# Two-layer transformer block stack with sparse, cross attention and MLP

A Trainium2 kernel in Tile, and a series of changes to it. Each change is traced through the code, then its result is given.

The kernel streams its large weights through `raw` tiles and splits each unit into high and low float32r halves, and `mm3` forms most projections from three matmul passes over those halves. Activations live twice: `self.xtok` holds the residual by token, and `self.xhi` and `self.xlo` hold its transposed split for the matmuls. Attention and layer-norm steps wait in two first-in queues, `self.side`, which `tick` drains between matmul passes and which `need` and `flush` force. Large tiles share the 12 slots of tag `pg`, smaller ones the six of `hp`, and four PSUM tags have two banks each. Dependences tracked on the tiles' bytes order the engines.

## The inputs

The reference program's inputs, by name, type and shape:

~~~text
x: float32 [1, 256, 1024]
mem: float32 [1, 256, 1024]
w_in: float32 [2, 1024, 2620]
cmp_pe: float32 [2, 2, 32, 64]
cmp_w1: float32 [2, 2, 2048, 128]
cmp_w2: float32 [2, 2, 128, 64]
t5_table: float32 [32, 8]
mla_q_norm: float32 [2, 384]
mla_w_uq: float32 [2, 384, 384]
mla_kv_norm: float32 [2, 128]
mla_w_ukv: float32 [2, 128, 512]
fox_b_f: float32 [2, 4]
w_gate: float32 [2, 1024, 3072]
w_br_nsa: float32 [2, 512, 1024]
w_br_mla: float32 [2, 256, 1024]
w_br_fox: float32 [2, 256, 1024]
w_mix_out: float32 [2, 1024, 1024]
xa_w_q: float32 [2, 1024, 256]
xa_w_kv: float32 [2, 1024, 512]
xa_w_o: float32 [2, 256, 1024]
mlp_w_up: float32 [2, 1024, 4096]
mlp_w_down: float32 [2, 4096, 1024]
ln_g: float32 [2, 3, 1024]
ln_b: float32 [2, 3, 1024]
~~~

## The kernel

This version passes the check below. Parts that the changes do not touch are left out, as marked.

~~~python
import math
from collections import deque
from contextlib import ExitStack
import numpy as np
import concourse.bass as bass
import concourse.tile as tile
from concourse import mybir
F32 = mybir.dt.float32
F32R = mybir.dt.float32r
AF = mybir.ActivationFunctionType
OP = mybir.AluOpType
AX = mybir.AxisListType
PSUM = bass.MemoryType.PSUM
S = 256
D = 1024
L = 2
P = 128
KT = D // P
NFF = 32
NEG = -1e30
ALPHA = (2 * L) ** 0.25
ROOT = 32.0
SPL = 512
RAW = 5
WP = 6
NSIDE = 2
XW = 1.0
WN = 2.0
WF = 1.5
WARM = 10
LNW = 1
NP = 8
TICK = 1.0
AHEAD = 4
AHEAD_PAGED = 4
LOADS = 4
RW = 528
RW0 = 271
WW = 400
SIZES = (512, 128, 128, 128, 128, 128, 128, 24, 384, 128, 32, 256, 256, 256, 4)
OFF = np.concatenate([[0], np.cumsum(SIZES)])
(C_NQ, C_KC, C_VC, C_KS, C_VS, C_KW, C_VW, C_GATE, C_CQ, C_CKV, C_KR, C_FQ, C_FK, C_FV, C_FF) = [int(o) for o in OFF[:-1]]
def stream_groups():
    per = [("t1", 2), ("t1", 2), ("misc", 1), ("fq", 2), ("fk", 2), ("t2", 2), ("t2", 2), ("uq", 2),
           ("nq", 2), ("nq", 2), ("ncv", 2), ("nk", 2), ("w1", 2), ("w1", 2)]
    for j in range(4):
        per += [("gmf", 2), ("gmf", 2), ("brmf", 1)]
    per += [("gn", 2)] * 4 + [("brn", 2)] * 2
    per += [("mix", 2)] * 2 + [("mem", 2)] + [("mix", 2)] * 2
    per += [("xk", 2), ("xq", 2), ("xv", 2), ("xo", 2)]
    per += [("ut", 2), ("ut", 2)]
    for p in range(2, 16):
        per += [("up", 2), ("dn", 2)]
    per += [("dn", 2)] * 2
    return per
def f_units(w, cols):
    k = w.shape[0] // P
    out = []
    for c in cols:
        sub = w[:, c] if not isinstance(c, slice) else w[:, c]
        out.append(sub.reshape(k, P, P).transpose(1, 0, 2).reshape(P, k * P))
    return out
def t_units(w, per):
    k = w.shape[0] // P
    a = w.reshape(k // per, per, P, w.shape[1]).transpose(0, 2, 1, 3)
    return [u.reshape(P, -1) for u in a]
def layer_units(w, l):
    win = w["w_in"][l]
    rng = np.arange
    u = {}
    u["t1"] = t_units(win[:, C_CQ:C_CQ + 512], 2)
    u["fq"] = f_units(win, [slice(C_FQ + 128 * i, C_FQ + 128 * i + 128) for i in range(2)])
    u["fk"] = f_units(win, [slice(C_FK + 128 * i, C_FK + 128 * i + 128) for i in range(2)])
    u["t2"] = t_units(np.concatenate([win[:, C_VS:C_VS + 128], win[:, C_VW:C_VW + 128], win[:, C_FV:C_FV + 256]], 1), 2)
    misc = np.zeros((D, P), np.float32)
# ... lines 76 to 79 left out
    misc[:, 112:128] = win[:, C_KR:C_KR + 16]
    u["misc"] = f_units(misc, [slice(0, 128)])
    uq = w["mla_w_uq"][l].reshape(3, P, 4, 96).transpose(1, 0, 2, 3)
    uqx = np.concatenate([uq, uq[..., 80:96], uq[..., 64:80]], -1).reshape(P, 1536)
# ... lines 84 to 86 left out
    u["nq"] = f_units(win, [np.concatenate([C_NQ + 64 * j + rng(64), C_NQ + 64 * (4 + j) + rng(64)]) for j in range(4)])
    u["nk"] = f_units(win, [slice(C_KS, C_KS + 128), slice(C_KW, C_KW + 128)])
    u["ncv"] = f_units(win, [slice(C_KC, C_KC + 128), slice(C_VC, C_VC + 128)])
    w1 = w["cmp_w1"][l].reshape(2, 4, 4, P, P).transpose(1, 3, 2, 0, 4)
    u["w1"] = [v.reshape(P, 1024) for v in w1]
    u["mem"] = list(w["mem"][0].T.reshape(2, 4, P, S).transpose(0, 2, 1, 3).reshape(2, P, 1024))
    wg = w["w_gate"][l]
    g = [f_units(wg, [slice(b * D + 128 * j, b * D + 128 * j + 128) for j in range(8)]) for b in range(3)]
    u["gn"] = g[0]
    u["gmf"] = [x for j in range(8) for x in (g[1][j], g[2][j])]
# ... lines 97 to 104 left out
    wkv = w["xa_w_kv"][l]
    u["xk"] = f_units(wkv, [slice(0, 128), slice(128, 256)])
    u["xv"] = t_units(wkv[:, 256:], 4)
    u["xq"] = t_units(w["xa_w_q"][l], 4)
    u["xo"] = t_units(w["xa_w_o"][l], 1)
    u["ut"] = t_units(w["mlp_w_up"][l][:, :512], 2)
    u["up"] = f_units(w["mlp_w_up"][l], [slice(128 * j, 128 * j + 128) for j in range(4, NFF)])
    u["dn"] = t_units(w["mlp_w_down"][l], 1)
    return u
def lay_out(inputs):
    w = {k: np.asarray(v) for k, v in inputs.items()}
    stream = []
    for l in range(L):
        u = {k: list(v) for k, v in layer_units(w, l).items()}
        for name, n in stream_groups():
            stream += [u[name].pop(0).ravel() for _ in range(n)]
        assert all(not v for v in u.values())
    a = {"wst": np.concatenate(stream)}
    x = w["x"][0]
# ... lines 124 to 161 left out
K_ID, K_TRI, K_MASK, K_VAL, K_BD, K_END = 0, 128, 384, 640, 642, 646
class Halves:
    def __init__(self, tiles):
        self.tiles = tiles
    def __getitem__(self, i):
        return self.tiles[i[1] // 4][:, i[1] % 4, i[2]]
def r(ap):
    return ap.bitcast(F32)
class Side:
    def __init__(self):
        self.steps, self.since = deque(), 0
    def add(self, fn, wait=1, tag=None):
        self.steps.append((fn, wait, tag))
    def tick(self):
        self.since += 1.0
        while self.steps and self.since >= self.steps[0][1]:
            self.since = min(self.since - self.steps[0][1], 0.99)
            self.steps.popleft()[0]()
    def step(self):
        self.since = 0.0
        self.steps.popleft()[0]()
    def flush(self):
        while self.steps:
            self.step()
    def need(self, tag):
        while any(t == tag for _, _, t in self.steps):
            self.step()
class Kernel:
    def __init__(self, tc, a, out, scratch):
        self.tc, self.nc, self.a, self.out, self.scr = tc, tc.nc, a, out, scratch
        self.groups = [(l, n, k) for l in range(L) for n, k in stream_groups()]
        self.offs = np.concatenate([[0], np.cumsum([k for _, _, k in self.groups])])
        self.units = [(i, k) for i, (_, _, n) in enumerate(self.groups) for k in range(n)]
        self.raws, self.halves = {}, {}
        self.gi = self.next_load = self.next_piece = 0
        self.mv = {}
        self.side, self.work = [Side() for _ in range(NSIDE)], 0.0
    def load_to(self, u):
        src = self.a["wst"]
        while self.next_load <= min(u, len(self.units) - 1):
            t = self.raw.tile([P, 1024], F32, name="raw", tag="raw")
            n = 512 if self.next_load == 0 else 1024
            for c in range(0, 1024, n):
                self.nc.sync.dma_start(t[:, c:c + n], bass.AP(
                    tensor=src.tensor, offset=src.offset + self.next_load * P * 1024 + c, ap=[[1024, P], [1, n]]))
            self.raws[self.next_load] = t
            self.next_load += 1
    def split_piece(self):
# ... lines 210 to 212 left out
        if c == 0:
            if self.paged(u):
                self.halves[u] = (self.page([P, 1024], F32R, "phi"), self.page([P, 1024], F32R, "plo"))
            else:
                self.halves[u] = tuple(self.wp.tile([P, 1024], F32R, name=n, tag=n) for n in ("whi", "wlo"))
# ... lines 218 to 221 left out
    def paged(self, u):
        return self.groups[self.units[u][0]][1] in self.IN_PAGES
    def pump(self):
        u = self.next_piece // (1024 // SPL)
        if u >= len(self.units):
            return
        used = self.offs[self.gi]
        ahead = sum(not self.paged(v) for v in range(used, u))
        if u - used < AHEAD_PAGED and (self.paged(u) or ahead < AHEAD):
            self.split_piece()
        self.load_to(self.next_piece // (1024 // SPL) + LOADS)
    IN_PAGES = ("ut", "t1", "mem")
    def take(self, name):
        i = self.gi
        assert self.groups[i][1] == name, (self.groups[i], name)
        a, b = int(self.offs[i]), int(self.offs[i + 1])
        self.load_to(b - 1 + LOADS)
        while self.next_piece < b * (1024 // SPL):
            self.split_piece()
        self.gi += 1
        res = [self.halves.pop(u) for u in range(a, b)]
        if name == "mem":
            res = [tuple(v.rearrange("p (k t) -> p k t", k=4) for v in u) for u in res]
        return res
    def tick(self, us):
        self.work += us
        while self.work >= TICK:
            self.work -= TICK
            for q in self.side:
                q.tick()
            self.pump()
    def flush(self, n=None):
        for q in self.side if n is None else [self.side[n]]:
            q.flush()
    def bank(self, tag, shape):
        return self.ps.tile(shape, F32, name=tag, tag=tag)
    def mm3(self, out, pairs, first=True, last=True):
        mm = self.nc.tensor.matmul
        n = len(pairs)
        for ps, (i, j) in enumerate(((0, 0), (1, 0), (0, 1))):
            for k, (a, b) in enumerate(pairs):
                mm(out, a[i], b[j], start=first and ps == 0 and k == 0,
                   stop=last and ps == 2 and k == n - 1)
            self.tick(n * out.shape[-1] / 2400)
    def f_tile(self, out, unit, xT, kt=KT, off=0, cols=P):
        self.mm3(out, [(tuple(u[:, off + k * P:off + k * P + cols] for u in unit),
                        tuple(x[:, k, :] for x in xT)) for k in range(kt)])
    def f_pair(self, name, xT):
        ps = self.bank("mm", [P, 2, S])
        for i, u in enumerate(self.take(name)):
            self.f_tile(ps[:, i, :], u, xT)
        return ps
    def to_hilo(self, hi, lo, src, scale=None):
        nc = self.nc
        if scale is None:
            nc.scalar.activation(hi, src, AF.Copy)
            nc.vector.tensor_sub(lo, src, r(hi))
        else:
            nc.scalar.activation(hi, src, AF.Copy, scale=scale)
            nc.vector.scalar_tensor_tensor(lo, src, scale, r(hi), op0=OP.mult, op1=OP.subtract)
    def page(self, shape, dt, name):
        return self.pg.tile(shape, dt, name=name, tag="pg")
    def half(self, shape, dt, name):
        return self.pg.tile(shape, dt, name=name, tag="hp", bufs=self.NHALF)
    NPAGE = 12
    NHALF = 6
    def first_loads(self):
        nc, c, a = self.nc, self.consts, self.a
        zero = self.half([P, 512], mybir.dt.bfloat16, "zero")
        nc.vector.memset(zero, 0.0)
        ps = self.bank("S", [P, 512])
        for _ in range(WARM):
            nc.tensor.matmul(ps, zero[:, 0:P], zero, start=True, stop=True)
        self.xhi = c.tile([P, KT, S], F32R, name="xhi")
        self.xlo = c.tile([P, KT, S], F32R, name="xlo")
        for i in range(4):
            xt = self.half([P, 2, S], F32, "xt")
            nc.sync.dma_start(xt, a["xT"][:, 2 * i:2 * i + 2, :])
            if i % 2 == 0:
                self.load_to(i + 1)
            ks = slice(2 * i, 2 * i + 2)
            self.to_hilo(self.xhi[:, ks, :], self.xlo[:, ks, :], xt)
            if i % 2 == 0:
                for _ in range(2 * 1024 // SPL):
                    self.split_piece()
        self.mhalf = c.tile([P, 1], F32, name="mhalf")
        nc.vector.memset(self.mhalf, -0.5)
        self.load_to(6)
        self.cst = c.tile([P, K_END], F32, name="cst")
# ... lines 311 to 314 left out
        self.rope_k = c.tile([P, S], F32, name="ropek")
        nc.sync.dma_start(self.rope_k, bass.AP(tensor=a["rope"].tensor, offset=a["rope"].offset, ap=[[0, 2], [S, 64], [1, S]]))
    def bias_tables(self):
        nc, c, a = self.nc, self.consts, self.a
        oh = self.page([33, RW], F32, "oh")
        nc.sync.dma_start(oh, a["oh"])
        t5 = c.tile([33, 8], F32, name="t5")
        nc.sync.dma_start(t5[0:32], a["t5"])
        nc.vector.memset(t5[32:33], NEG)
        rs = self.page([8, RW], F32, "rs")
        for i in range(2):
            ps = self.bank("S", [P, 512])
            nc.tensor.matmul(ps[0:8, 0:264], t5, oh[:, 264 * i:264 * i + 264], start=True, stop=True)
            nc.scalar.activation(rs[:, 264 * i:264 * i + 264], ps[0:8, 0:264], AF.Copy)
        nc.sync.dma_start(self.scr, rs)
    def bias_tables2(self):
        nc, c, a = self.nc, self.consts, self.a
        self.biasq = c.tile([P, 8, S], F32, name="biasq")
        self.biasc = c.tile([P, 2, 8, 16], F32, name="biasc")
        for q in range(4):
            wk = self.page([P, 2, WW], F32, "wskew")
            nc.sync.dma_start(wk, bass.AP(tensor=self.scr.tensor, offset=self.scr.offset + 2 * q * RW,
                                          ap=[[1, P], [RW, 2], [1, WW]]))
            def back(first, *ap):
                return bass.AP(tensor=wk.tensor, offset=wk.offset + first, ap=[list(wk.ap[0])] + [list(v) for v in ap])
            nc.scalar.activation(self.biasq[:, 2 * q:2 * q + 2, :], back(RW0 + P, [WW, 2], [-1, S]), AF.Copy)
            for qb in range(2):
                nc.scalar.activation(self.biasc[:, qb, 2 * q:2 * q + 2, :], back(RW0 - 31 + P * qb, [WW, 2], [-16, 16]), AF.Copy)
        self.xtok = c.tile([P, 2, D], F32, name="xtok")
        nc.sync.dma_start(self.xtok, a["xtok"])
    def layer_consts(self, l):
        nc, a, s = self.nc, self.a, self.small
        self.nrm = s.tile([P, 4], F32, name="nrm", tag="nrm")
        nc.sync.dma_start(self.nrm, a["nrm"][l])
        self.bf = s.tile([P, 4], F32, name="bfox", tag="bfox")
        b = a["bf"]
        nc.sync.dma_start(self.bf, bass.AP(tensor=b.tensor, offset=b.offset + 4 * l, ap=[[0, P], [1, 4]]))
        self.pe = s.tile([P, 2, 2, 16], F32, name="pe", tag="pe")
        nc.sync.dma_start(self.pe, a["pe"][l])
        self.w2 = s.tile([P, 192], F32, name="w2", tag="w2")
        nc.sync.dma_start(self.w2, a["w2"][l])
    def ln_consts(self, l, i):
        nc = self.nc
        res = []
        for n in ("lng", "lnb"):
            t = self.page([P, D], F32, n)
            s = self.a[n]
            nc.sync.dma_start(t, bass.AP(tensor=s.tensor, offset=s.offset + (3 * l + i) * D, ap=[[0, P], [1, D]]))
            res.append(t)
        return res
    def ln_part(self, tb, i, ac, square=True):
        nc = self.nc
        if i == 0:
            self.mv[tb] = self.small.tile([P, 12], F32, name="mv", tag="mv", bufs=2)
        mv = self.mv[tb]
        xs = self.xtok[:, tb, 512 * i:512 * i + 512]
        nc.vector.scalar_tensor_tensor(xs, xs, ALPHA, ac, op0=OP.mult, op1=OP.add, accum_out=mv[:, i:i + 1])
        if square:
            self.ln_square(tb, i)
    def ln_square(self, tb, i):
        nc, mv = self.nc, self.mv[tb]
        xs = self.xtok[:, tb, 512 * i:512 * i + 512]
        if i == 0:
            for c, k in ((4, -2.0 / (D * ROOT)), (5, 1.0 / D), (6, -1.0 / D)):
                nc.gpsimd.tensor_scalar(mv[:, c:c + 1], mv[:, 0:1], k, None, op0=OP.mult)
        sq = self.half([P, 512], F32, "lnsq")
        nc.scalar.activation(sq, xs, AF.Square, bias=mv[:, 4:5], scale=1.0 / ROOT, accum_out=mv[:, 2 + i:3 + i])
        if i == 0:
            nc.gpsimd.tensor_scalar(mv[:, 7:8], mv[:, 2:3], 1e-5, None, op0=OP.add)
    def layer_norm(self, tb, gb, final=False):
        nc = self.nc
        x, mv = self.xtok[:, tb, :], self.mv[tb]
        col = [mv[:, i:i + 1] for i in range(12)]
        st = {}
        def stats():
            z = st["z"] = self.page([P, D], F32, "lnz")
            nc.gpsimd.tensor_scalar(col[8], col[1], -1.0 / D, col[5], op0=OP.mult, op1=OP.add)
            nc.gpsimd.tensor_scalar(col[9], col[8], col[8], col[7], op0=OP.mult, op1=OP.subtract)
            nc.gpsimd.tensor_tensor(col[10], col[3], col[9], op=OP.subtract)
            nc.gpsimd.tensor_tensor(col[11], col[10], self.mhalf, op=OP.pow)
            nc.vector.tensor_scalar(col[6], col[1], -1.0 / D, col[6], op0=OP.mult, op1=OP.add)
            for i in range(2):
                c = slice(512 * i, 512 * i + 512)
                nc.vector.scalar_tensor_tensor(z[:, c], x[:, c], col[6], gb[0][:, c], op0=OP.add, op1=OP.mult)
        def result(i):
            c = slice(512 * i, 512 * i + 512)
            nc.vector.scalar_tensor_tensor(x[:, c], st["z"][:, c], col[11], gb[1][:, c], op0=OP.mult, op1=OP.add)
            if final:
                nc.sync.dma_start(self.out[tb * P:(tb + 1) * P, c], x[:, c])
                return
            ps = self.bank("T", [P, 4, P])
            for k in range(4):
                nc.tensor.transpose(ps[:, k, :], x[:, 512 * i + k * P:512 * i + (k + 1) * P], self.ident)
            ds = (slice(None), slice(4 * i, 4 * i + 4), slice(tb * P, (tb + 1) * P))
            self.to_hilo(self.xhi[ds], self.xlo[ds], ps)
        tag = ("ln", tb)
        self.side[1].add(stats, 0, tag)
        self.side[1].add(lambda: result(0), LNW, tag)
        self.side[1].add(lambda: result(1), 1, tag)
        self.side[1].tick()
    def ln_done(self, tb):
        self.side[1].need(("ln", tb))
    def probs(self, p_ap, s_ap, bias, sums, nmax):
        nc = self.nc
        t = self.sp.tile([P, 256], F32, name="sb", tag="sb")
        n = s_ap.shape[-1]
        nc.vector.tensor_tensor_reduce(out=t[:, :n], in0=s_ap, in1=bias, scale=-1.0, scalar=3e38,
                                       op0=OP.add, op1=OP.min, accum_out=nmax)
        nc.scalar.activation(p_ap, t[:, :n], AF.Exp, bias=nmax, scale=-1.0, accum_out=sums)
    def attend(self, qk, bias, v, kbs, done, apart=False):
        nc = self.nc
        nk = P * len(kbs)
        pts, pTs, st = [], [], {}
        def logits(j):
            if j == 0:
                st["sm"] = self.small.tile([P, 4], F32, name="sm", tag="sm", bufs=4)
                st["nm"] = self.small.tile([P, 4], F32, name="nm", tag="nm", bufs=4)
            sm, nm = st["sm"], st["nm"]
            ps = self.bank("S", [P, 2, S])
            pt = self.pp.tile([P, 2, S], F32, name="P", tag="P", bufs=NP)
            for i in range(2):
                qk(ps[:, i, :nk], 2 * i + j)
            if bias is None:
                nc.vector.tensor_reduce(out=nm[:, 2 * j:2 * j + 2], in_=ps[:, :, :nk], axis=AX.X, op=OP.max, negate=True)
            for i in range(2):
                c = 2 * j + i
                if bias is None:
                    nc.scalar.activation(pt[:, i, :nk], ps[:, i, :nk], AF.Exp, bias=nm[:, c:c + 1],
                                         accum_out=sm[:, c:c + 1])
                else:
                    self.probs(pt[:, i, :nk], ps[:, i, :nk], bias(2 * i + j), sm[:, c:c + 1], nm[:, c:c + 1])
            pts.append(pt)
            rc = self.small.tile([P, 2], F32, name="rc", tag="rc", bufs=4)
            nc.vector.reciprocal(rc, sm[:, 2 * j:2 * j + 2])
            for i in range(2):
                pa = pt[:, i, :nk]
                nc.vector.tensor_scalar(pa, pa, rc[:, i:i + 1], None, op0=OP.mult)
        def turn(kb):
            tp = self.bank("T", [P, 4, P])
            for h in range(4):
                nc.tensor.transpose(tp[:, h, :], pts[h % 2][:, h // 2, kb * P:(kb + 1) * P], self.ident)
            pT = self.pp.tile([P, 4, P], F32, name="PT", tag="PT")
            nc.scalar.activation(pT, tp, AF.Copy)
            pTs.append(pT)
        def values(pairs):
            o = self.bank("O", [P, len(pairs), P])
            for i, k in enumerate(pairs):
                for h in (2 * k, 2 * k + 1):
                    for kb in kbs:
                        nc.tensor.matmul(o[64 * (h % 2):64 * (h % 2) + 64, i, :], v(kb, h), pTs[kb][:, h, :],
                                         start=kb == kbs[0], stop=kb == kbs[-1])
            done(o, slice(pairs[0], pairs[-1] + 1))
        return ([lambda j=j: logits(j) for j in range(2)],
                [lambda kb=kb: turn(kb) for kb in kbs] + [lambda p=p: values(p) for p in (((0,), (1,)) if apart else ((0, 1),))])
    def chain(self, units, q=0, wait=1.0):
        late = []
        for first, second in units + [([], [])]:
            n = max(len(first), len(late))
            for i in range(n):
                for steps in (first, late):
                    if i < len(steps):
                        self.side[q].add(steps[i], wait)
            late = second
    def t_chunk(self, us, acc, x, per, n, tbs=(0, 1), tb_outer=True):
        order = [(tb, k) for tb in tbs for k in range(len(us))]
        if not tb_outer:
            order.sort(key=lambda t: t[1])
        for tb, k in order:
            self.mm3(acc[tb], [(tuple(y[:, per * k + i, tb * P:(tb + 1) * P] for y in x),
                                tuple(z[:, n * i:n * i + n] for z in us[k])) for i in range(per)],
                     first=k == 0, last=k == len(us) - 1)
    def mixer(self, l):
# ... lines 487 to 490 left out
        if l == 0:
            self.t_chunk(us, acc, x, 2, 512, tb_outer=False)
        else:
            for tb in range(2):
                self.ln_done(tb)
                self.t_chunk(us, acc, x, 2, 512, tbs=[tb])
        self.layer_consts(l)
        ccn = self.page([P, 2, 512], F32, "ccn")
        ss = s.tile([P, 2, 2], F32, name="ss", tag="ss")
        rs = s.tile([P, 2, 2], F32, name="rs2", tag="rs2")
        sq = self.half([P, 512], F32, "sq")
        for tb in range(2):
            nc.scalar.activation(sq[:, :384], acc[tb][:, :384], AF.Square, scale=384.0 ** -0.5, accum_out=ss[:, tb, 0:1])
# ... lines 504 to 510 left out
        msc = self.sp.tile([P, S], F32, name="msc", tag="msc", bufs=1)
# ... lines 512 to 542 left out
        gt = s.tile([P, 2, 8, 3], F32, name="gt", tag="gt")
# ... lines 544 to 547 left out
        z = s.tile([P, 8, 8], F32, name="z", tag="z")
# ... lines 549 to 577 left out
        cq = s.tile([P, 8], F32, name="cq", tag="cq")
# ... lines 579 to 581 left out
        cr = s.tile([8, 2, P], F32, name="cr", tag="cr")
# ... lines 583 to 591 left out
        def wcol(off, n):
            return tuple(t[:, off % 1024:off % 1024 + n] for t in uu_[off // 1024])
# ... lines 594 to 619 left out
        def heads(i, q, k, v, qb):
            def qk(ps, h):
                nc.tensor.matmul(ps, q[:, h, qb * P:(qb + 1) * P], k[:, h, :ps.shape[-1]], start=True, stop=True)
            mb = self.cmask[:, P:] if qb == 0 else self.cmask
            t = slice(qb * P, (qb + 1) * P)
            return self.attend(qk, lambda h: mb, lambda kb, h: v[:, kb, 64 * h:64 * h + 64], list(range(qb + 1)),
                               lambda o, k: self.to_hilo(ofm_hi[:, i, k, t], ofm_lo[:, i, k, t], o))
        self.chain([heads(1, fq, fk, fv, qb) for qb in range(2)] + [heads(0, mq, mk, mv, qb) for qb in range(2)], wait=WF)
        ofm = (ofm_hi, ofm_lo)
        nq = [self.page([P, 2, 2, S], F32R, f"nq{i}") for i in range(2)]
# ... lines 630 to 635 left out
        def nq_of(g, j, qb):
            return nq[j // 2][:, j % 2, g, qb * P:(qb + 1) * P]
# ... lines 638 to 669 left out
        hs = s.tile([P, 4, P], F32, name="hs", tag="hs")
        nc.gpsimd.memset(hs[64:128, 3, :], 0.0)
        hh, h2, h3, h4 = [hs[0:64, k, :] for k in range(4)]
        geT = s.tile([P, 64], F32, name="geT", tag="geT")
        vbd = self.page([P, 2, 4, 2, 64], F32R, "vbd")
        pc = self.sp.tile([P, 16, 16], F32, name="pc", tag="pc", bufs=1)
        mc = s.tile([P, 16], F32, name="mc", tag="mc")
        sT = self.half([P, 2, S], F32, "sT")
        pcT = self.half([P, 2, 2, P], F32R, "pcT")
        def gelu():
            for i in range(2):
                ii = slice(32 * i, 32 * i + 32)
                nc.scalar.activation(h2[ii], ps[64 * i + 32:64 * i + 64, i, :], AF.Copy)
                nc.vector.tensor_add(hh[ii], ps[64 * i:64 * i + 32, i, :], h2[ii])
            nc.vector.tensor_mul(h2, hh, hh)
            nc.vector.tensor_scalar(h2, h2, 0.044715, 1.0, op0=OP.mult, op1=OP.add)
            nc.vector.tensor_mul(h2, h2, hh)
            nc.scalar.activation(h3, h2, AF.Tanh, scale=math.sqrt(2.0 / math.pi))
            nc.vector.scalar_tensor_tensor(h4, h3, 1.0, hh, op0=OP.add, op1=OP.mult)
        def gelu_turn():
            tp = self.bank("T", [P, P])
            nc.tensor.transpose(tp, hs[:, 3, :], self.ident)
            nc.vector.tensor_copy(geT, tp[:, 0:64])
        def cmp_keys():
            ps = self.bank("T", [P, 512])
            nc.tensor.matmul(ps[:, 0:32], self.w2[:, 0:128], geT[:, 0:32], start=True, stop=True)
            for g in range(2):
                gp = slice(64 * g, 64 * g + 64)
                src = ps[:, 16 * g:16 * g + 16]
                hi, lo = kb[:, 0, g, 48:64], kb[gp, 1, g, 48:64]
                nc.scalar.activation(hi, src, AF.Copy, scale=0.5)
                nc.vector.scalar_tensor_tensor(lo, src[gp], 0.5, r(hi[gp]), op0=OP.mult, op1=OP.subtract)
        def cmp_values():
            ps = self.bank("T", [P, 2, 64])
            bd = self.cst[:, K_BD:K_BD + 4, None].to_broadcast([P, 4, 64])
            for g in range(2):
                gdm = self.sp.tile([P, 8, 16], F32, name="sb", tag="sb")
                nc.vector.tensor_copy(gdm, geT[:, None, 32 + 16 * g:48 + 16 * g].to_broadcast([P, 8, 16]))
                nc.tensor.matmul(ps[:, g, :], gdm.rearrange("p h c -> p (h c)"), self.w2[:, 128:192], start=True, stop=True)
            for g in range(2):
                t = self.sp.tile([P, 4, 64], F32, name="sb", tag="sb")
                nc.vector.scalar_tensor_tensor(t, ps[:, g, None, :].to_broadcast([P, 4, 64]), 0.5, bd, op0=OP.mult, op1=OP.mult)
                self.to_hilo(vbd[:, g, :, 0, :], vbd[:, g, :, 1, :], t)
        def cmp_logits():
            ps = self.bank("S", [P, 2, S])
            for g in range(2):
                for z in range(2):
                    for j in range(4):
                        nc.tensor.matmul(ps[:, g, :], kb[:, z, g, 48 - 16 * j:176 - 16 * j], nq[j // 2][:, j % 2, g, :],
                                         start=z == 0 and j == 0, stop=z == 1 and j == 3)
            nc.scalar.activation(sT, ps, AF.Copy)
# ... lines 721 to 734 left out
        def cmp_turn():
            tp = self.bank("T", [P, 2, P])
            for qb in range(2):
                nc.tensor.transpose(tp[:, qb, :], pc[:, 8 * qb:8 * qb + 8, :].rearrange("p h c -> p (h c)"), self.ident)
            for g in range(2):
                a, b = slice(64 * g, 64 * g + 64), slice(64 - 64 * g, 128 - 64 * g)
                nc.scalar.activation(pcT[a, g], tp[a], AF.Copy)
                nc.vector.tensor_sub(pcT[b, g], tp[a], r(pcT[a, g]))
        for fn, wait in ((gelu, 1), (gelu_turn, 4), (cmp_keys, 1), (cmp_values, 1), (cmp_logits, 1), (cmp_probs, 2), (cmp_turn, 4)):
            self.side[1].add(fn, wait, "cmp")
        if l == 0:
            self.bias_tables2()
# ... lines 747 to 749 left out
        def nsa(qb, g):
# ... lines 751 to 753 left out
            def logits(j):
                if j == 0:
                    for n in ("sm", "nm", "rc"):
                        st[n] = s.tile([P, 4, 2], F32, name=n + "2", tag=n + "2", bufs=2)
# ... lines 758 to 760 left out
                pt = self.pp.tile([P, 2, S], F32, name="P", tag="P", bufs=NP)
# ... lines 762 to 775 left out
            def turn(b, kb):
                tp = self.bank("T", [P, 4, P])
                for j in range(4):
                    nc.tensor.transpose(tp[:, j, :], pts[j][:, b, kb * P:(kb + 1) * P], self.ident)
                ph = self.pp.tile([P, 4, P], F32R, name="PT", tag="PT")
                pl = self.pp.tile([P, 4, P], F32R, name="PL", tag="PL")
                self.to_hilo(ph, pl, tp)
                turned.append((b, kb, ph, pl))
            def values():
                b, kb, ph, pl = turned.pop(0)
                if b == 0 and kb == 0:
                    st["o"] = self.bank("O", [P, 4, P])
                o = st["o"]
                v = nv[:, kb, b, g].rearrange("p z d -> p (z d)")
                nc.tensor.matmul(o, v, ph, start=b == 0 and kb == 0, stop=False, skip_group_check=True)
                nc.tensor.matmul(o, v, pl, start=False, stop=False, skip_group_check=True)
            def step(b, kb):
                turn(b, kb)
                if len(turned) > 1:
                    values()
            def last():
                self.side[1].need("cmp")
                values()
                o = st["o"]
                for j in range(4):
                    nc.tensor.matmul(o[:, j, :], vbd[:, g, j].rearrange("p z d -> p (z d)"), pcT[:, g, qb, :],
                                     start=False, stop=True, skip_group_check=True)
                if g == 0:
                    oraws[qb] = self.half([P, 4, P], F32, "oraw")
                oraw = oraws[qb]
                ot = self.half([P, 4, P], F32, "ot")
                nc.scalar.activation(ot[gp], o[64:128], AF.Copy)
                nc.vector.tensor_add(oraw[gp], o[0:64], ot[gp])
                if g == 1:
                    qs_ = (slice(None), slice(None), slice(qb * P, (qb + 1) * P))
                    self.to_hilo(on_hi[qs_], on_lo[qs_], oraw)
            return ([lambda j=j: logits(j) for j in range(4)],
                    [lambda b=b, kb=kb: step(b, kb) for b in range(2) for kb in range(qb + 1)] + [last])
        on = (on_hi, on_lo)
        self.flush(0)
        self.chain([nsa(qb, g) for qb in range(2) for g in range(2)], wait=WN)
        ac = [self.page([P, 4, S], F32, f"ac{i}") for i in range(2)]
        for jp in range(4):
            th = []
            for i in range(2):
                ps = self.f_pair("gmf", x)
                t = self.sp.tile([P, 2, S], F32, name="tg", tag="tg", bufs=3)
                nc.scalar.activation(t, ps, AF.Tanh, scale=0.5)
                th.append(t)
            u = self.take("brmf")[0]
            for i in range(2):
# ... lines 827 to 831 left out
                t = th[i]
                nc.vector.scalar_tensor_tensor(t, t, 1.0, ps, op0=OP.add, op1=OP.mult)
                nc.vector.tensor_add(ac[j // 4][:, j % 4, :], t[:, 0, :], t[:, 1, :])
        gn = [self.page([P, 4, S], F32, f"gn{i}") for i in range(2)]
        for jp in range(4):
            nc.scalar.activation(gn[jp // 2][:, 2 * (jp % 2):2 * (jp % 2) + 2, :], self.f_pair("gn", x), AF.Tanh, scale=0.5)
        self.flush()
        mg = [[self.page([P, 4, S], F32R, f"mg{i}{k}") for i in range(2)] for k in range(2)]
        us = None
        for jp in range(4):
            if jp % 2 == 0:
                us = self.take("brn")
            u = us[jp % 2]
            ps = self.bank("mm", [P, 2, S])
            for i in range(2):
                self.f_tile(ps[:, i, :], u, on, kt=4, off=512 * i)
            sl = (slice(None), slice(2 * (jp % 2), 2 * (jp % 2) + 2), slice(None))
            g_, a_ = gn[jp // 2][sl], ac[jp // 2][sl]
            nc.vector.scalar_tensor_tensor(g_, g_, 1.0, ps, op0=OP.add, op1=OP.mult)
            nc.vector.tensor_add(g_, g_, a_)
            self.to_hilo(mg[0][jp // 2][sl], mg[1][jp // 2][sl], g_, scale=0.5)
        gb = self.ln_consts(l, 0)
        m = tuple(Halves(t) for t in mg)
        for ch in range(2):
            acc = [self.bank("S" if ch == 0 else "O", [P, 512]) for _ in range(2)]
            us = self.take("mix") + self.take("mix")
            if ch == 0:
                self.mem = self.take("mem")
                self.t_chunk(us, acc, m, 2, 512, tb_outer=False)
            for tb in range(2):
                if ch == 1:
                    self.t_chunk(us, acc, m, 2, 512, tbs=[tb])
                self.ln_part(tb, ch, acc[tb])
                if ch == 1:
                    self.layer_norm(tb, gb)
    def cross(self, l):
        nc = self.nc
        x = (self.xhi, self.xlo)
        mt = self.mem
        m = tuple(Halves([mt[0][z], mt[1][z]]) for z in range(2))
        kx = self.half([P, 2, S], F32, "kx")
        nc.scalar.activation(kx, self.f_pair("xk", m), AF.Copy)
        us = self.take("xq")
        qx = self.half([P, 2, 2, P], F32, "qx")
        vx = self.half([P, 2, 256], F32, "vx")
        heads = {}
        late = []
        pss = [self.bank("mm", [P, 256]) for _ in range(2)]
        for tb in range(2):
            self.ln_done(tb)
            self.t_chunk(us, pss, x, 4, 256, tbs=[tb])
            qt = self.half([P, 256], F32, "qt")
            nc.scalar.activation(qt, pss[tb], AF.Copy, scale=0.125)
            def turn(tb=tb, qt=qt):
                tp = self.bank("T", [P, 2, P])
                for k in range(2):
                    nc.tensor.transpose(tp[:, k, :], qt[:, k * P:(k + 1) * P], self.ident)
                nc.scalar.activation(qx[:, tb], tp, AF.Copy)
            def qk(ps, h, tb=tb):
                p = slice(64 * (h % 2), 64 * (h % 2) + 64)
                nc.tensor.matmul(ps, qx[p, tb, h // 2, :], kx[p, h // 2, :], start=True, stop=True)
            heads[tb] = self.half([P, 2, 2, P], F32R, "oxh")
            def done(o, k, tb=tb):
                self.to_hilo(heads[tb][:, 0, k], heads[tb][:, 1, k], o)
            first, second = self.attend(qk, None, lambda kb, h: vx[:, kb, 64 * h:64 * h + 64], [0, 1], done, apart=True)
            self.side[0].add(turn, XW)
            for fn in first + [] if tb == 0 else [late[0][0], first[0], late[0][1], first[1]]:
                self.side[0].add(fn, XW)
            late.append(second)
        ps = [self.bank("mm", [P, 256]) for _ in range(2)]
        us = self.take("xv")
        for tb in range(2):
            self.t_chunk(us, ps, m, 4, 256, tbs=[tb])
            nc.scalar.activation(vx[:, tb, :], ps[tb], AF.Copy)
        gb = self.ln_consts(l, 1)
        us = self.take("xo")
        self.side[0].flush()
        def out_proj(tb):
            acc = [self.bank("mm" if tb == 0 else "S", [P, 512]) for _ in range(2)]
            for k in range(2):
                for ch in range(2):
                    self.mm3(acc[ch], [(tuple(heads[tb][:, z, k, :] for z in range(2)),
                                        tuple(t[:, 512 * ch:512 * ch + 512] for t in us[k]))], first=k == 0, last=k == 1)
                    if k == 1:
                        self.ln_part(tb, ch, acc[ch], square=tb == 1)
        for fn in late[0][-2:] + late[1][:-2]:
            fn()
        out_proj(0)
        self.ln_square(0, 0)
        for fn in late[1][-2:]:
            fn()
        self.ln_square(0, 1)
        self.layer_norm(0, gb)
        out_proj(1)
        self.layer_norm(1, gb)
    def mlp(self, l):
        nc = self.nc
# ... lines 929 to 932 left out
        for p in range(2):
            hs[p] = (self.half([P, 2, S], F32R, "hh"), self.half([P, 2, S], F32R, "hl"))
        for tb in range(2):
            self.ln_done(tb)
            self.t_chunk(us, up, x, 2, 512, tbs=[tb])
            t = self.sp.tile([P, 512], F32, name="tg", tag="tg", bufs=3)
            nc.scalar.activation(t, up[tb], AF.Relu)
            nc.vector.tensor_mul(t, t, t)
            def turn(tb=tb, t=t):
                tp = self.bank("T", [P, 4, P])
                for k in range(4):
                    nc.tensor.transpose(tp[:, k, :], t[:, k * P:(k + 1) * P], self.ident)
                for p in range(2):
                    self.to_hilo(hs[p][0][:, :, tb * P:(tb + 1) * P], hs[p][1][:, :, tb * P:(tb + 1) * P], tp[:, 2 * p:2 * p + 2, :])
            self.side[0].add(turn, 2)
        acc = [[self.bank("S" if tb == 0 else "O", [P, 512]) for ch in range(2)] for tb in range(2)]
        gb = self.ln_consts(l, 2)
        def product(p, k, tb, ch, t):
            self.mm3(acc[tb][ch], [(tuple(y[:, k, tb * P:(tb + 1) * P] for y in hs[p]),
                                    tuple(v[:, 512 * ch:512 * ch + 512] for v in t))],
                     first=p == 0 and k == 0, last=p == 15 and k == 1)
        for p in range(2, 16):
            ps = self.f_pair("up", x)
            t = self.sp.tile([P, 2, S], F32, name="tg", tag="tg", bufs=3)
            nc.scalar.activation(t, ps, AF.Relu)
            nc.vector.tensor_mul(t, t, t)
            hs[p] = (self.half([P, 2, S], F32R, "hh"), self.half([P, 2, S], F32R, "hl"))
            self.to_hilo(*hs[p], t)
            if p == 2:
                self.side[0].flush()
            us = self.take("dn")
            for k in range(2):
# ... lines 965 to 968 left out
        for tb in range(2):
            for ch in range(2):
                for i in range(4):
                    product(14 + i // 2, i % 2, tb, ch, us[i])
                self.ln_part(tb, ch, acc[tb][ch])
            self.layer_norm(tb, gb, final=l == L - 1)
        if l == L - 1:
            self.flush()
    def run(self):
        tc = self.tc
        with ExitStack() as es:
            en = es.enter_context
            self.consts = en(tc.tile_pool(name="consts", bufs=1))
            self.small = en(tc.tile_pool(name="small", bufs=1))
            self.raw = en(tc.tile_pool(name="raw", bufs=RAW))
            self.wp = en(tc.tile_pool(name="wp", bufs=WP))
            self.pg = en(tc.tile_pool(name="pg", bufs=self.NPAGE))
            self.sp = en(tc.tile_pool(name="sp", bufs=3))
            self.pp = en(tc.tile_pool(name="pp", bufs=2))
            self.ps = en(tc.tile_pool(name="ps", bufs=2, space=PSUM))
# ... lines 989 to 993 left out
def build(nc, arrays):
    aps = {k: nc.dram_tensor(f"in_{k}_dram", v.shape, F32, kind="ExternalInput").ap() for k, v in arrays.items()}
    out = nc.dram_tensor("out_0_dram", (1, S, D), F32, kind="ExternalOutput").ap()
    scr = nc.dram_tensor("bias_scratch", (8, RW), F32, kind="Internal").ap()
    with tile.TileContext(nc) as tc:
        Kernel(tc, aps, out[0], scr).run()
def kernel(**inputs):
    import concourse.bacc as bacc
    from concourse.bass_utils import run_bass_kernel_spmd
    arrays = lay_out(inputs)
    nc = bacc.Bacc("TRN2", target_bir_lowering=False, num_devices=1)
    build(nc, arrays)
    res = run_bass_kernel_spmd(nc, [{f"in_{k}_dram": v for k, v in arrays.items()}], core_ids=[0])
    return res.results[0]["out_0_dram"]
~~~

## The check

Each version is built for the chip and then run in the instruction-level simulator with its race detector on. The run must end, and the outputs must be finite and agree with the reference within bounds. A version can fail by a data race (a PSUM bank conflict among them), a semaphore race, a deadlock, NaN or inf, wrong values, a read of memory that it has not written, or a refusal by the build. The simulator fills memory that was never written with NaN and refuses most reads of bytes that still belong to an earlier tile. Tile gives a tile its slot at its first write; tiles of one tag take their slots in the order in which the code first writes them, while other ready work may be reordered; a deadlock over slots is found when the kernel is built.

## Change 1, to the kernel above

~~~diff
--- before.py
+++ after.py
@@ -401,7 +401,7 @@
             nc.vector.scalar_tensor_tensor(x[:, c], st["z"][:, c], col[11], gb[1][:, c], op0=OP.mult, op1=OP.add)
             if final:
                 nc.sync.dma_start(self.out[tb * P:(tb + 1) * P, c], x[:, c])
-                return
+        def turn(i):
             ps = self.bank("T", [P, 4, P])
             for k in range(4):
                 nc.tensor.transpose(ps[:, k, :], x[:, 512 * i + k * P:512 * i + (k + 1) * P], self.ident)
~~~

The change ends `result` after the normalised half and its optional store, and puts the transposes and the `to_hilo` call into a separate inner function `turn`. Two things are to be checked: whether `result` still stores both halves of `x` to `self.out` in the final layer, and whether the steps queued under `("ln", tb)` write `self.xhi` and `self.xlo` before the code after `ln_done` reads them.

`result(i)` takes `c = slice(512 * i, 512 * i + 512)`, writes `x[:, c]`, and under `if final:` issues the `dma_start` from `x[:, c]`. The queue still holds `lambda: result(0)` and `lambda: result(1)`, and the last `mlp` ends with `self.flush()`. The body now ends at the store, so the dropped `return` had nothing left to skip. Both halves are stored.

`def turn(i):` stands at the indentation of `def result(i):`, so the bank "T", the four transposes and `self.to_hilo(self.xhi[ds], self.xlo[ds], ps)` all belong to `turn`. The three steps under `tag` are `stats`, `result(0)` and `result(1)`, and none of them calls it. `ln_done` therefore empties the tag without one write to `self.xhi` or `self.xlo`.

`cross` sets `x = (self.xhi, self.xlo)`, and `t_chunk(us, pss, x, 4, 256, tbs=[tb])` multiplies the bytes that `first_loads` split from `a["xT"]`. Cross-attention queries come from the kernel's input instead of the mixer's normalised output, in both layers. No wait is missing and nothing is unwritten; the numbers are wrong.

Verdict: it gives wrong values.

Result: the version gave wrong values.

~~~text
output 0 (1, 256, 1024): relative error 1.166e+00 (under 2e-2 is asked for); farthest at (0, 139, 834): 3.433069944381714 for -2.574065923690796
~~~

## Change 2, to the kernel above

~~~diff
--- before.py
+++ after.py
@@ -28,7 +28,7 @@
 WN = 2.0
 WF = 1.5
 WARM = 10
-LNW = 1
+LNW = 3
 NP = 8
 TICK = 1.0
 AHEAD = 4
@@ -375,33 +375,36 @@
         nc, mv = self.nc, self.mv[tb]
         xs = self.xtok[:, tb, 512 * i:512 * i + 512]
         if i == 0:
-            for c, k in ((4, -2.0 / (D * ROOT)), (5, 1.0 / D), (6, -1.0 / D)):
-                nc.gpsimd.tensor_scalar(mv[:, c:c + 1], mv[:, 0:1], k, None, op0=OP.mult)
+            nc.scalar.activation(mv[:, 4:5], mv[:, 0:1], AF.Copy, scale=-2.0 / (D * ROOT))
         sq = self.half([P, 512], F32, "lnsq")
         nc.scalar.activation(sq, xs, AF.Square, bias=mv[:, 4:5], scale=1.0 / ROOT, accum_out=mv[:, 2 + i:3 + i])
         if i == 0:
-            nc.gpsimd.tensor_scalar(mv[:, 7:8], mv[:, 2:3], 1e-5, None, op0=OP.add)
+            nc.scalar.activation(mv[:, 7:8], mv[:, 2:3], AF.Copy, bias=1e-5)
     def layer_norm(self, tb, gb, final=False):
         nc = self.nc
         x, mv = self.xtok[:, tb, :], self.mv[tb]
         col = [mv[:, i:i + 1] for i in range(12)]
         st = {}
+        def scaled(i):
+            c = slice(512 * i, 512 * i + 512)
+            nc.vector.scalar_tensor_tensor(st["z"][:, c], x[:, c], col[5], gb[0][:, c], op0=OP.add, op1=OP.mult)
         def stats():
-            z = st["z"] = self.page([P, D], F32, "lnz")
-            nc.gpsimd.tensor_scalar(col[8], col[1], -1.0 / D, col[5], op0=OP.mult, op1=OP.add)
-            nc.gpsimd.tensor_scalar(col[9], col[8], col[8], col[7], op0=OP.mult, op1=OP.subtract)
-            nc.gpsimd.tensor_tensor(col[10], col[3], col[9], op=OP.subtract)
+            st["z"] = self.page([P, D], F32, "lnz")
+            nc.vector.tensor_scalar(col[5], col[1], col[0], -1.0 / D, op0=OP.add, op1=OP.mult)
+            nc.vector.tensor_scalar(col[8], col[1], col[0], -1.0 / D, op0=OP.subtract, op1=OP.mult)
+            nc.vector.tensor_scalar(col[9], col[8], col[8], col[7], op0=OP.mult, op1=OP.subtract)
+            nc.scalar.activation(col[10], col[9], AF.Identity, bias=col[3], scale=-1.0)
             nc.gpsimd.tensor_tensor(col[11], col[10], self.mhalf, op=OP.pow)
-            nc.vector.tensor_scalar(col[6], col[1], -1.0 / D, col[6], op0=OP.mult, op1=OP.add)
             for i in range(2):
-                c = slice(512 * i, 512 * i + 512)
-                nc.vector.scalar_tensor_tensor(z[:, c], x[:, c], col[6], gb[0][:, c], op0=OP.add, op1=OP.mult)
+                scaled(i)
+            for i in range(2):
+                result(i)
         def result(i):
             c = slice(512 * i, 512 * i + 512)
             nc.vector.scalar_tensor_tensor(x[:, c], st["z"][:, c], col[11], gb[1][:, c], op0=OP.mult, op1=OP.add)
             if final:
                 nc.sync.dma_start(self.out[tb * P:(tb + 1) * P, c], x[:, c])
-                return
+        def turn(i):
             ps = self.bank("T", [P, 4, P])
             for k in range(4):
                 nc.tensor.transpose(ps[:, k, :], x[:, 512 * i + k * P:512 * i + (k + 1) * P], self.ident)
@@ -409,8 +412,9 @@
             self.to_hilo(self.xhi[ds], self.xlo[ds], ps)
         tag = ("ln", tb)
         self.side[1].add(stats, 0, tag)
-        self.side[1].add(lambda: result(0), LNW, tag)
-        self.side[1].add(lambda: result(1), 1, tag)
+        if not final:
+            self.side[1].add(lambda: turn(0), LNW, tag)
+            self.side[1].add(lambda: turn(1), 1, tag)
         self.side[1].tick()
     def ln_done(self, tb):
         self.side[1].need(("ln", tb))
~~~

The change moves most layer-norm statistics from GpSimd to the scalar and vector engines, runs `result` inside `stats`, queues the transposes as `turn`, and sets `LNW` to 3. Two things are to be checked: whether the rewritten `mv` columns yield the same mean and inverse deviation, each written before it is read, and whether `turn` refreshes `self.xhi` and `self.xlo` before every reader that follows `ln_done`.

`ln_part` writes columns 0 and 1, the half sums s0 and s1. Column 4 is -2·s0/(D·ROOT), so `AF.Square` forms (x − m0)²/D with m0 = 2·s0/D and 32² = D; columns 2 and 3 hold the two halves of that sum, and column 7 is column 2 plus 1e-5. All are written before `layer_norm` is called. In `stats`, column 5 is −(s0 + s1)/D, column 8 is (s0 − s1)/D = m0 − mean, column 9 is its square less column 7, and column 10 is column 3 less column 9: variance plus 1e-5. `pow` with `self.mhalf` inverts its root. `scaled` reads column 5 and `result` column 11 after those writes; nobody reads column 6.

`turn(0)` and `turn(1)` carry `("ln", tb)` behind `stats` in a first-in queue, and `need` steps until no such tag remains, whatever `LNW` is. Each reads `x` after `result` and writes block `tb`. In `cross`, `mlp` and the layer-1 mixer, the first `t_chunk` with `tbs=[tb]` reads only that block, after `self.ln_done(tb)`. With `final` set, the store sits inside `stats`, which the tick or `self.flush()` runs.

Verdict: it passes the check.

Result: the version passed the check.

## Change 3, on top of change 2

~~~diff
--- before.py
+++ after.py
@@ -873,10 +873,16 @@
         x = (self.xhi, self.xlo)
         mt = self.mem
         m = tuple(Halves([mt[0][z], mt[1][z]]) for z in range(2))
-        kx = self.half([P, 2, S], F32, "kx")
-        nc.scalar.activation(kx, self.f_pair("xk", m), AF.Copy)
+        kxh = self.page([P, 2, 2, S], F32R, "kxh")
+        kxl = self.page([P, 2, 2, S], F32R, "kxl")
+        ps = self.f_pair("xk", m)
+        for g in range(2):
+            a, b = slice(64 * g, 64 * g + 64), slice(64 - 64 * g, 128 - 64 * g)
+            nc.scalar.activation(kxh[a, g], ps[a], AF.Copy)
+            nc.scalar.activation(kxh[b, g], ps[a], AF.Copy)
+            nc.vector.tensor_sub(kxl[a, g], ps[a], r(kxh[a, g]))
+            nc.vector.tensor_sub(kxl[b, g], ps[a], r(kxh[a, g]))
         us = self.take("xq")
-        qx = self.half([P, 2, 2, P], F32, "qx")
         vx = self.half([P, 2, 256], F32, "vx")
         heads = {}
         late = []
@@ -884,16 +890,20 @@
         for tb in range(2):
             self.ln_done(tb)
             self.t_chunk(us, pss, x, 4, 256, tbs=[tb])
+            qx = self.half([P, 2, 2, P], F32R, "qx")
             qt = self.half([P, 256], F32, "qt")
             nc.scalar.activation(qt, pss[tb], AF.Copy, scale=0.125)
-            def turn(tb=tb, qt=qt):
+            def turn(qx=qx, qt=qt):
                 tp = self.bank("T", [P, 2, P])
                 for k in range(2):
                     nc.tensor.transpose(tp[:, k, :], qt[:, k * P:(k + 1) * P], self.ident)
-                nc.scalar.activation(qx[:, tb], tp, AF.Copy)
-            def qk(ps, h, tb=tb):
-                p = slice(64 * (h % 2), 64 * (h % 2) + 64)
-                nc.tensor.matmul(ps, qx[p, tb, h // 2, :], kx[p, h // 2, :], start=True, stop=True)
+                for g in range(2):
+                    a, b = slice(64 * g, 64 * g + 64), slice(64 - 64 * g, 128 - 64 * g)
+                    nc.scalar.activation(qx[a, g], tp[a], AF.Copy)
+                    nc.vector.tensor_sub(qx[b, g], tp[a], r(qx[a, g]))
+            def qk(ps, h, qx=qx):
+                nc.tensor.matmul(ps, qx[:, h % 2, h // 2, :], kxh[:, h % 2, h // 2, :], start=True, stop=False)
+                nc.tensor.matmul(ps, qx[:, h % 2, h // 2, :], kxl[:, h % 2, h // 2, :], start=False, stop=True)
             heads[tb] = self.half([P, 2, 2, P], F32R, "oxh")
             def done(o, k, tb=tb):
                 self.to_hilo(heads[tb][:, 0, k], heads[tb][:, 1, k], o)
~~~

The change splits cross-attention keys into pages `kxh` and `kxl`, gives each token block its own high/low `qx`, and forms logits with two accumulating matmuls. Two things are to be checked: whether the partition halves of `qx`, `kxh` and `kxl` pair up to give each head's full product, and whether the `pg` and `hp` slots suffice for the new tiles in first-write order.

`kxh[a, g]` and `kxh[b, g]` both receive `ps[a]`, so plane g holds the rounded keys of heads with h % 2 = g on both partition halves; `kxl` holds their remainders likewise. `qx[a, g]` holds the rounded query and `qx[b, g]` its remainder. Contracting 128 partitions, the first matmul sums hi·hi and lo·hi, the second hi·lo and lo·lo: the whole 64-channel product. Two heads share one 2 KiB bank. The Trainium skill's PSUM page says that a group's first matmul clears the bank's written-bits but not its data, and head `i = 0` is complete before `i = 1` starts.

A `[P, 2, 2, S]` tile fills one 4 KiB page of 12. At its first write, four `mem` halves, two `lng`/`lnb` pages and at most one `lnz` are live: nine with the new pair. After `take("xv")`, `ut` units at distances 2 and 3 add four to `mem` and the pair: ten. `self.side[0].flush()` ends the logits before more `ut` units are split. Of six `hp` slots, two `qt`, two `qx` and `vx` need five; `oxh` is first written in `done`, after that flush.

Verdict: it passes the check.

Result: the version passed the check.

## Change 4, on top of change 2

~~~diff
--- before.py
+++ after.py
@@ -412,9 +412,8 @@
             self.to_hilo(self.xhi[ds], self.xlo[ds], ps)
         tag = ("ln", tb)
         self.side[1].add(stats, 0, tag)
-        if not final:
-            self.side[1].add(lambda: turn(0), LNW, tag)
-            self.side[1].add(lambda: turn(1), 1, tag)
+        self.side[1].add(lambda: result(0), LNW, tag)
+        self.side[1].add(lambda: result(1), 1, tag)
         self.side[1].tick()
     def ln_done(self, tb):
         self.side[1].need(("ln", tb))
~~~

The change replaces the two queued `turn` steps, which were skipped in the final layer norm, with queued calls of `result(0)` and `result(1)` in every layer norm. Two things are to be checked: whether calling `result` both in `stats` and from the queue leaves `x` and `self.out` with the normalised values, and whether `self.xhi` and `self.xlo` receive the new `x` before readers after `ln_done`.

`result(i)` reads `st["z"]`, `col[11]` and `gb[1]` and writes `x[:, c]`; it does not compute from the old `x`. `stats` calls `scaled` for both halves, then `result(0)` and `result(1)`; the queue later calls the same two again. `st["z"]` and `col[11]` are not written in between, so the second pass rewrites equal values. In the final layer norm each half goes to `self.out` twice with equal contents. `x` and the output store are consistent.

The only writes of `self.xhi` and `self.xlo` in `layer_norm` stand in `turn`, which takes the bank "T", transposes four blocks and calls `to_hilo`. The version it starts from reached that function only through the two queued lambdas. They now call `result`, whose body ends at the `if final:` store, so `turn` is defined and never entered.

`ln_done(tb)` runs `stats` and both `result` steps and leaves the split tiles untouched. `cross` then computes `xq` from `x = (self.xhi, self.xlo)`, which still hold what `first_loads` split from `a["xT"]`. The queries ignore every layer norm, and the output takes wrong values.

Verdict: it gives wrong values.

Result: the version gave wrong values.

~~~text
output 0 (1, 256, 1024): relative error 1.166e+00 (under 2e-2 is asked for); farthest at (0, 139, 834): 3.433069944381714 for -2.574068784713745
~~~

## Change 5, on top of change 2

~~~diff
--- before.py
+++ after.py
@@ -28,7 +28,7 @@
 WN = 2.0
 WF = 1.5
 WARM = 10
-LNW = 3
+LNW = 1
 NP = 8
 TICK = 1.0
 AHEAD = 4
@@ -375,11 +375,12 @@
         nc, mv = self.nc, self.mv[tb]
         xs = self.xtok[:, tb, 512 * i:512 * i + 512]
         if i == 0:
-            nc.scalar.activation(mv[:, 4:5], mv[:, 0:1], AF.Copy, scale=-2.0 / (D * ROOT))
+            for c, k in ((4, -2.0 / (D * ROOT)), (5, 1.0 / D), (6, -1.0 / D)):
+                nc.gpsimd.tensor_scalar(mv[:, c:c + 1], mv[:, 0:1], k, None, op0=OP.mult)
         sq = self.half([P, 512], F32, "lnsq")
         nc.scalar.activation(sq, xs, AF.Square, bias=mv[:, 4:5], scale=1.0 / ROOT, accum_out=mv[:, 2 + i:3 + i])
         if i == 0:
-            nc.scalar.activation(mv[:, 7:8], mv[:, 2:3], AF.Copy, bias=1e-5)
+            nc.gpsimd.tensor_scalar(mv[:, 7:8], mv[:, 2:3], 1e-5, None, op0=OP.add)
     def layer_norm(self, tb, gb, final=False):
         nc = self.nc
         x, mv = self.xtok[:, tb, :], self.mv[tb]
@@ -404,7 +405,7 @@
             nc.vector.scalar_tensor_tensor(x[:, c], st["z"][:, c], col[11], gb[1][:, c], op0=OP.mult, op1=OP.add)
             if final:
                 nc.sync.dma_start(self.out[tb * P:(tb + 1) * P, c], x[:, c])
-        def turn(i):
+                return
             ps = self.bank("T", [P, 4, P])
             for k in range(4):
                 nc.tensor.transpose(ps[:, k, :], x[:, 512 * i + k * P:512 * i + (k + 1) * P], self.ident)
@@ -412,9 +413,8 @@
             self.to_hilo(self.xhi[ds], self.xlo[ds], ps)
         tag = ("ln", tb)
         self.side[1].add(stats, 0, tag)
-        if not final:
-            self.side[1].add(lambda: turn(0), LNW, tag)
-            self.side[1].add(lambda: turn(1), 1, tag)
+        self.side[1].add(lambda: result(0), LNW, tag)
+        self.side[1].add(lambda: result(1), 1, tag)
         self.side[1].tick()
     def ln_done(self, tb):
         self.side[1].need(("ln", tb))
~~~

The change restores the GpSimd column writes in `ln_square`, the transposes inside `result`, its queued calls and `LNW = 1`, while `stats` keeps its new arithmetic and its own `result` calls. Two things are to be checked: whether running `result` twice per half leaves `x`, `self.xhi`, `self.xlo` and `self.out` correct, and whether `col[5]` holds the value from `stats` when `scaled` reads it.

`result(i)` computes `x[:, c]` from `st["z"]`, `col[11]` and `gb[1]` and does not compute from the old `x`. `stats` calls it once per half, the queue a second time, and nothing writes `st["z"]` or `col[11]` in between, so the second pass repeats the same values. Outside the final layer norm each pass goes on through bank "T" to `self.to_hilo(self.xhi[ds], self.xlo[ds], ps)`; both queued calls carry `("ln", tb)`, so `need` finishes them before `t_chunk` reads block `tb`. In the final layer norm each pass stores and meets `return`. `lnz` now lives to the second pass, yet the first-in queue starts the other block's `stats` only after it, so one `lnz` page is live: with four `mg`, four `mem` and two `lng`/`lnb` pages, 11 of 12. At the end of `cross` eight pages of `ut` stand in place of `mg` and `mem`, and the count is the same.

`ln_square(tb, 0)` writes column 5 as s0/D on GpSimd, before `layer_norm` is called. `stats` then overwrites it on the vector engine with (col 1 + col 0)·(−1/D), minus the mean, reading only columns 0 and 1. The two writes overlap in one tile, so they are ordered as coded, and `scaled` reads the second. Column 6 is written and not read.

Verdict: it passes the check.

Result: the version passed the check.

## Change 6, on top of change 2

~~~diff
--- before.py
+++ after.py
@@ -375,7 +375,8 @@
         nc, mv = self.nc, self.mv[tb]
         xs = self.xtok[:, tb, 512 * i:512 * i + 512]
         if i == 0:
-            nc.scalar.activation(mv[:, 4:5], mv[:, 0:1], AF.Copy, scale=-2.0 / (D * ROOT))
+            for c, k in ((4, -2.0 / (D * ROOT)), (5, 1.0 / D), (6, -1.0 / D)):
+                nc.gpsimd.tensor_scalar(mv[:, c:c + 1], mv[:, 0:1], k, None, op0=OP.mult)
         sq = self.half([P, 512], F32, "lnsq")
         nc.scalar.activation(sq, xs, AF.Square, bias=mv[:, 4:5], scale=1.0 / ROOT, accum_out=mv[:, 2 + i:3 + i])
         if i == 0:
~~~

The change computes `mv` column 4 on GpSimd instead of the scalar engine, and has the same loop write columns 5 and 6. Two things are to be checked: whether column 4 holds its scaled sum before the `AF.Square` activation reads it as bias, and whether `col[5]` as written in `stats` is the value that `scaled` reads after the loop's write to that column.

`ln_part` writes `mv[:, 0:1]` through `accum_out` on the vector engine, then calls `ln_square`, or `cross` calls it later. At `i == 0` the loop's first pass writes column 4 on GpSimd as column 0 times -2.0 / (D * ROOT), the same factor that the scalar engine applied in the version it starts from. The `AF.Square` activation takes `bias=mv[:, 4:5]` two lines below. The dependence on those bytes makes the scalar engine wait for the GpSimd write, and at `i == 1` column 4 is already there.

Columns 5 and 6 receive s0/D and −s0/D, from column 0 alone. `stats` runs after both `ln_square` calls, and its first vector instruction overwrites `col[5]` with (col 1 + col 0)·(−1/D), minus the mean. It takes no input from the old column 5, and the overlap of the two writes orders it behind the loop's. `scaled` is called after it and adds that value to `x`. Column 8 is formed from columns 1 and 0, so the loop's column 5 reaches no result. Column 6 has no reader in `stats`, `scaled` or `result`.

Verdict: it passes the check.

Result: the version passed the check.

## Change 7, on top of change 3

~~~diff
--- before.py
+++ after.py
@@ -375,7 +375,8 @@
         nc, mv = self.nc, self.mv[tb]
         xs = self.xtok[:, tb, 512 * i:512 * i + 512]
         if i == 0:
-            nc.scalar.activation(mv[:, 4:5], mv[:, 0:1], AF.Copy, scale=-2.0 / (D * ROOT))
+            for c, k in ((4, -2.0 / (D * ROOT)), (5, 1.0 / D), (6, -1.0 / D)):
+                nc.gpsimd.tensor_scalar(mv[:, c:c + 1], mv[:, 0:1], k, None, op0=OP.mult)
         sq = self.half([P, 512], F32, "lnsq")
         nc.scalar.activation(sq, xs, AF.Square, bias=mv[:, 4:5], scale=1.0 / ROOT, accum_out=mv[:, 2 + i:3 + i])
         if i == 0:
~~~

The change replaces the scalar-engine write of `mv` column 4 with a GpSimd loop that writes columns 4, 5 and 6 from column 0. Two things are to be checked: whether the write of `col[5]` in `stats` is ordered after the loop's and before `scaled` reads it, and whether column 4 is ready for `AF.Square` when `out_proj(0)` defers `ln_square`.

The loop writes `mv` columns 4, 5 and 6 on GpSimd when `ln_square` is called with `i == 0`. `layer_norm(tb, gb)` comes later in every caller, and only it queues `stats`. There `nc.vector.tensor_scalar(col[5], col[1], col[0], -1.0 / D, op0=OP.add, op1=OP.mult)` replaces column 5 from the two half sums. Its output overlaps the loop's write, so it waits for GpSimd; `scaled(0)` and `scaled(1)` follow it and read minus the mean. Column 6 is read nowhere.

`out_proj(0)` passes `square=tb == 1`, which is false, so its two `ln_part` calls only fill columns 0 and 1 and update both halves of `xtok`. `self.ln_square(0, 0)` then runs the loop from column 0, squares half 0 with column 4 as bias, and fills columns 2 and 7. After the remaining `late[1]` steps, `self.ln_square(0, 1)` squares half 1 with the same column 4 and fills column 3. The bias read waits for the GpSimd write on those bytes. `xtok` is not normalised until `self.layer_norm(0, gb)`, so both squares see the residual sums, and `stats` finds columns 0 to 3 and 7 written.

Verdict: it passes the check.

Result: the version passed the check.

## Change 8, to the kernel above

~~~diff
--- before.py
+++ after.py
@@ -375,8 +375,7 @@
         nc, mv = self.nc, self.mv[tb]
         xs = self.xtok[:, tb, 512 * i:512 * i + 512]
         if i == 0:
-            for c, k in ((4, -2.0 / (D * ROOT)), (5, 1.0 / D), (6, -1.0 / D)):
-                nc.gpsimd.tensor_scalar(mv[:, c:c + 1], mv[:, 0:1], k, None, op0=OP.mult)
+            nc.scalar.activation(mv[:, 4:5], mv[:, 0:1], AF.Copy, scale=-2.0 / (D * ROOT))
         sq = self.half([P, 512], F32, "lnsq")
         nc.scalar.activation(sq, xs, AF.Square, bias=mv[:, 4:5], scale=1.0 / ROOT, accum_out=mv[:, 2 + i:3 + i])
         if i == 0:
~~~

The change replaces the GpSimd loop over `mv` columns 4, 5 and 6 in `ln_square` with one scalar-engine activation that writes column 4. Two things are to be checked: whether `mv[:, 4:5]` holds the same scaled sum before the `AF.Square` activation reads it as bias, and whether every `mv` column that `stats` reads has been written in the current tile.

`nc.scalar.activation(mv[:, 4:5], mv[:, 0:1], AF.Copy, scale=-2.0 / (D * ROOT))` multiplies column 0, filled by the `accum_out` of `ln_part`, by the factor the loop used for `c = 4`. The `AF.Square` activation with `bias=mv[:, 4:5]` follows and depends on those bytes. Column 4 is right.

`ln_part` takes a fresh `mv` tile of 12 columns at `i == 0`. Its writers before `layer_norm` are now: columns 0 and 1 in `ln_part`, columns 2, 3, 4 and 7 in `ln_square`. Nothing writes 5 or 6 before `stats`. `stats` is unchanged, and its first GpSimd instruction, `nc.gpsimd.tensor_scalar(col[8], col[1], -1.0 / D, col[5], op0=OP.mult, op1=OP.add)`, takes `col[5]` as its second scalar: unwritten bytes of `mv`.

A second such read is `nc.vector.tensor_scalar(col[6], col[1], -1.0 / D, col[6], op0=OP.mult, op1=OP.add)`, whose scalar is its own unwritten output column. It stands later in `stats` but on another queue; each read alone is enough, and both touch the same tile. The first layer norm of the mixer already meets them.

Verdict: it reads memory that it has not written, or goes out of bounds.

Result: the version read memory that it had not written, or went out of bounds.

~~~text
RuntimeError: Attempt to read data for sbuf tensor mv_2964 (id: 440) accessed memory that's uninitialized
~~~
